# A change to a kernel

A Trainium2 kernel in raw Bass. Each change is traced through the code before it is run; then its result is given, and at the end why.

## The inputs

From the reference program:

~~~python
D_MODEL = 1024
BATCH = 1
SEQ = 256
DEPTH = 1
DEC_BATCH = 8
DEC_SEQ = 8
PAST_LEN = 2048
PAGE_SIZE = 128
D_MIX = D_MODEL
D_CONV = D_MIX // 2
D_HGRN = D_MIX - D_CONV
CONV_WIDTH = 3
CONV_GROUPS = 8
HGRN_EXPAND = 128
HGRN_HEADS = D_HGRN // HGRN_EXPAND
DK = HGRN_EXPAND
DV = D_HGRN // HGRN_HEADS
CHUNK = 64
N_EXPERTS = 32
TOP_K = 4
D_FF = D_MODEL
SWIGLU_LIMIT = 7.0
SWIGLU_ALPHA = 1.702
EPS = 1e-6
D_PROJ = 3 * D_CONV + 4 * D_HGRN
kernel_name = "hybrid_shortconv_hgrn2_moe_step"
_drawn_inputs = setup_inputs
def setup_inputs(seed: int = 0) -> dict:
    key = jax.random.key(seed)
    ks = jax.random.split(key, 24)
    nrm = lambda k, s, sc: jax.random.normal(k, s, jnp.float32) * sc
    return {
        "x_prompt": nrm(ks[0], (BATCH, SEQ, D_MODEL), 1.0),
        "x_sample": nrm(ks[1], (DEC_BATCH, DEC_SEQ, D_MODEL), 1.0),
        "state_conv": nrm(ks[2], (DEPTH, DEC_BATCH, CONV_WIDTH - 1, D_CONV), 1.0),
        "state_hgrn": nrm(ks[3], (DEPTH, DEC_BATCH, HGRN_HEADS, DK, DV), 0.3),
        "lb_logits": nrm(ks[4], (DEPTH + 1, D_HGRN), 0.5),
        "norm_mix_w": 1.0 + nrm(ks[5], (DEPTH, D_MODEL), 0.02),
        "w_in": nrm(ks[6], (DEPTH, D_MODEL, D_PROJ), D_MODEL ** -0.5),
        "conv_w": nrm(ks[7], (DEPTH, CONV_WIDTH, D_CONV), CONV_WIDTH ** -0.5),
        "conv_b": nrm(ks[8], (DEPTH, D_CONV), 0.01),
        "gnorm_w": 1.0 + nrm(ks[9], (DEPTH, D_HGRN), 0.02),
        "w_out": nrm(ks[10], (DEPTH, D_MIX, D_MODEL), D_MIX ** -0.5),
        "norm_ffn_w": 1.0 + nrm(ks[11], (DEPTH, D_MODEL), 0.02),
        "router_w": nrm(ks[12], (DEPTH, D_MODEL, N_EXPERTS), D_MODEL ** -0.5),
        "router_b": nrm(ks[13], (DEPTH, N_EXPERTS), 0.01),
        "w_gate": nrm(ks[14], (DEPTH, N_EXPERTS, D_MODEL, D_FF), D_MODEL ** -0.5),
        "b_gate": nrm(ks[15], (DEPTH, N_EXPERTS, D_FF), 0.01),
        "w_up": nrm(ks[16], (DEPTH, N_EXPERTS, D_MODEL, D_FF), D_MODEL ** -0.5),
        "b_up": nrm(ks[17], (DEPTH, N_EXPERTS, D_FF), 0.01),
        "w_down": nrm(ks[18], (DEPTH, N_EXPERTS, D_FF, D_MODEL), D_FF ** -0.5),
        "b_down": nrm(ks[19], (DEPTH, N_EXPERTS, D_MODEL), 0.01),
        "final_norm_w": 1.0 + nrm(ks[20], (D_MODEL,), 0.02),
    }
def setup_inputs(seed=0):
    import zlib
    import numpy as np
    out = dict(_drawn_inputs(seed))
    spreads = {}
    factors = {'b_gate': 8.0, 'b_up': 22.028, 'b_down': 8.0, 'final_norm_w': 8.622}
    for name, (base, spread) in spreads.items():
        noise = np.random.default_rng([zlib.crc32(name.encode()), seed]).standard_normal(out[name].shape)
        drawn = base * np.exp(spread * noise) if base else spread * noise
        out[name] = __import__('jax').numpy.asarray(drawn.astype(out[name].dtype))
    for name, factor in factors.items():
        out[name] = (out[name] * factor).astype(out[name].dtype)
    return out
~~~

## The kernel

This version passes the check below. Parts that the changes do not touch are left out, as marked.

~~~python
import concourse.bass as bass
from concourse import mybir
from contextlib import ExitStack
def hybrid_shortconv_hgrn2_moe_step(nc, A):
    f32, bf16, u8 = mybir.dt.float32, mybir.dt.bfloat16, mybir.dt.uint8
    i32, u32 = mybir.dt.int32, mybir.dt.uint32
    ALU, ACT, AX = mybir.AluOpType, mybir.ActivationFunctionType, mybir.AxisListType
    D = 1024
    KT = D // 128
    NP, NSEQ, LS = 256, 8, 8
    NT = NP + NSEQ * LS
    TOK = [(0, 128), (128, 128), (256, 64)]
    NH = 4
    E = 32
    SLOTS = 64
    ROUNDS = NT // SLOTS
    HALF = D // 2
    WIDE = [D, D, HALF]
    TOPK = 4
    LIMIT, ALPHA, EPS = 7.0, 1.702, 1e-6
# ... lines 21 to 24 left out
    LPE = 12
    MATS = 3 * E
    GROUP_AT = (8, 12, 0, 4, 16)
    NG_ = len(GROUP_AT)
    SLOTS_IN_RING = 4 * NG_
    FIRST = 2
# ... lines 31 to 41 stand in the diff
        special = (L_S0, L_S0 + 1, L_S0 + NR, L_S0 + NR + 1, L_BIAS, L_BIAS + 1)
        return 16 * sum(1 for q in range(L % NR, L + 1, NR) if q not in special)
# ... lines 44 to 60 left out
    LAST = [0, 6, 3]
# ... lines 62 to 66 left out
    with ctx:
        def sb(name, shape, dt=f32):
            return ctx.enter_context(nc.sbuf_tensor(name, shape, dt))
        def sem(name):
            return ctx.enter_context(nc.semaphore(name))
        ring = sb("ring", [128, SLOTS_IN_RING, 2048])
        x = sb("x", [128, 2 * D + HALF])
        R1 = sb("R1", [128, 5120])
        RT = sb("RT", [128, 2560])
        R4 = sb("R4", [128, 2656])
# ... lines 77 to 79 left out
        def view(region, at, pattern=None, **kw):
            n = 1
            for v in kw.pop("shape"):
                n *= v
            ap = region[:, at:at + n]
            return ap.rearrange(pattern, **kw) if pattern else ap
        xb = [x[:, 0:D], x[:, D:2 * D], x[:, 2 * D:2 * D + HALF]]
# ... lines 87 to 92 left out
        yout = view(R1, 0, "p (b d) -> p b d", shape=(3, D), b=3)
        junk2 = view(R1, 3072, shape=(D,))
# ... lines 95 to 106 left out
        h2f = view(RT, 0, "p (b d) -> p b d", shape=(2, D), b=2)
        kTok = view(R3, 1280, "p (n d) -> p n d", shape=(10, 128), n=10)
        stP = view(RT, 0, "p (h d) -> p h d", shape=(4, 128), h=4)
        tailT = view(RT, 512, shape=(512,))
# ... lines 111 to 125 stand in the diff
        roundStart = consts[:, 546:554]
        seqMask = consts[:, 554:562]
        expId = consts[:, 562:594]
        levMask = sb("levMask", [128, NLEV, 128], u8)
        fold = sb("fold", [128, 64])
        fours = sb("fours", [128, E])
        halfIota = sb("halfIota", [128, 4 * SLOTS])
        levMaskS = sc[:, 3, 384:432].bitcast(u8).rearrange("p (l t) -> p l t", l=3)
# ... lines 134 to 143 stand in the diff
        oml = sb("oml", [128, 4])
        epsT = sb("epsT", [128, 1])
        tail = sb("tail", [128, 4, 18])
        st = sb("st", [128, 24])
# ... lines 148 to 151 left out
        ex = sb("ex", [128, 3, 4])
        comb = sb("comb", [128, 3, E + 1])
        sel = sb("sel", [128, 3, E], bf16)
        posm = sb("posm", [128, 3, E + 1])
# ... lines 156 to 162 stand in the diff
        lateIn = [sem(f"late_in{g}") for g in range(NG_)]
        endIn = sem("end_in")
# ... lines 165 to 167 left out
        s0Out, stOut, tailOut, yOut = sem("s0_out"), sem("state_out"), sem("tail_out"), sem("y_out")
        parMM, histMM, xTMM, projMM, levMM, oMM = sem("par_mm"), sem("hist_mm"), sem("xT_mm"), sem("proj_mm"), sem("lev_mm"), sem("o_mm")
# ... lines 170 to 172 left out
        wUsed = sem("w_used")
        xgMM, gtMM, xgTMM, hidTMM, scatMM = sem("xg_mm"), sem("gt_mm"), sem("xgT_mm"), sem("hidT_mm"), sem("scat_mm")
# ... lines 175 to 180 left out
        sigDone, xgOut, gtOut, hidTOut = sem("sig_done"), sem("xg_out"), sem("gt_out"), sem("hidT_out")
        finSq, finRoot = sem("fin_sq"), sem("fin_root")
# ... lines 183 to 186 left out
                                                         sem("sel_done"), sem("pos_out"))
        h2Parts, roundsDone, histOut, epsOut, maskOut = (sem("h2_parts"), sem("rounds_done"), sem("hist_out"), sem("eps_out"),
# ... lines 189 to 196 stand in the diff
        busyOut = sem("busy_out")
        identIn, foldOut, foldMM, finFoldMM, earlyP = sem("ident_in"), sem("fold_out"), sem("fold_mm"), sem("fin_fold_mm"), sem("early_p")
        rwOut = sem("rw_out")
        lgPartMM, lgPartOut = sem("lg_part_mm"), sem("lg_part_out")
        vSelDone, s0Scaled, tailIn, biasDone, biasPart, biasRest, ehDone = (sem("vsel_done"), sem("s0_scaled"), sem("tail_in"),
# ... lines 202 to 215 left out
        START = 1
        def bank(h):
            return 2 + 2 * (h % 2) + h // 2
        def credit(eng, *sems):
            for s in sems:
# ... lines 221 to 229 stand in the diff
                        one_round(r)
                        close_round(r)
# ... lines 232 to 239 stand in the diff
        def _(sp):
            def load_matrix(i, e, m):
                g = i % NG_
                at = GROUP_AT[g]
                sp.dma_start(ring[:, at:at + 4, :].rearrange("p s n -> p (s n)"), w_exp[m][e]).then_inc(groupIn[g], 16)
                sp.sem_inc(lateIn[g], 16)
            def load_half(i, e, m, half):
                g = i % NG_
                at = GROUP_AT[g] + 2 * half
                sp.dma_start(ring[:, at:at + 2, :].rearrange("p s n -> p (s n)"),
                             w_exp[m][e, :, 4 * D * half:4 * D * half + 4 * D]).then_inc((groupIn, lateIn)[half][g], 16)
# ... lines 251 to 269 left out
            sp.dma_start(rw[:], A["router_w"][0].rearrange("(k p) e -> p k e", p=128)).then_inc(routerIn, 16)
            sp.dma_start(rb[:], A["router_b"][0].partition_broadcast(128)).then_inc(routerIn, 16)
            sp.wait_ge(projMM, load_done(L_BIAS + 1 - NR))
            for m in range(3):
                for part in range(4):
                    sp.dma_start(biasRaw[32 * part:32 * part + 32, D * m:D * m + D], b_exp[m]).then_inc(biasIn, 16)
            for c in range(4):
                sp.wait_ge(projMM, load_done(L_WOUT + c - NR))
                sp.dma_start(slot_k(L_WOUT + c, D), w_out[:, 2 * c:2 * c + 2, :]).then_inc(ringIn[(L_WOUT + c) % NR], 16)
# ... lines 279 to 299 stand in the diff
                    load_half(i, e, m, 0)
                    if i == MATS - 1:
                        sp.wait_ge(wUsed, used(3))
                        load_quarter(i, e, m, 2, lateIn[i % NG_])
                        sp.wait_ge(wUsed, used(4))
                        load_quarter(i, e, m, 3, endIn)
                    else:
                        sp.wait_ge(wUsed, used(4))
                        load_half(i, e, m, 1)
# ... lines 309 to 336 stand in the diff
            sp.wait_ge(tailOut, 32)
        @block.gpsimd
        def _(pool):
# ... lines 340 to 346 left out
            for p in range(2):
                pool.tensor_tensor(vSel[p], v[:, 2, 128 * p:128 * p + 128].unsqueeze(1).broadcast_to([128, 4, 128]),
                                   seqMask[:, 0:4].unsqueeze(2).broadcast_to([128, 4, 128]), ALU.mult).then_inc(vSelDone, 1)
# ... lines 350 to 354 left out
            def pick(value, par):
                pool.sem_inc(aloneP, 1)
                pool.tensor_copy(eh[:, par, :], expCol[:, value].broadcast_to([128, SLOTS])).then_inc(ehDone, 1)
            pool.wait_ge(tailIn, 1)
            def one_round(r):
                pool.wait_ge(ehDone, r * (E + 1) + START)
# ... lines 361 to 371 stand in the diff
            further_rounds(pool, one_round)
        @block.scalar
        def _(act):
            credit(act, sigDone, xgOut, gtOut, hidTOut, yHigh, yMid)
            act.dma_start(parRows[:], A["par_rows"]).then_inc(parIn, 16)
            act.dma_start(histRows[0:16, :], A["state_conv"][0].rearrange("b w c -> (b w) c")).then_inc(histIn, 16)
            act.wait_ge(epsOut, 1)
            act.activation(st[:, 22:23], epsT[:], ACT.Sqrt).then_inc(warm, 1)
            for b in range(3):
# ... lines 381 to 384 left out
                if b < 2:
                    act.wait_ge(ssqDone, b + 1)
                    total = st[:, b:b + 1]
# ... lines 388 to 479 left out
            def bring_table(func, n):
                act.wait_ge(warm, n)
                act.activation(st[:, 22:23], epsT[:], func).then_inc(warm, 1)
# ... lines 483 to 499 left out
            act.activation(tailT[0:18, :], ps[0:18, 7, :], ACT.Copy).then_inc(tailTOut, 1)
            act.wait_ge(tailTOut, 1)
            act.dma_start(A["new_conv_prompt"][0, 0], tailT[0:2, :]).then_inc(tailOut, 16)
# ... lines 503 to 559 stand in the diff
            def did(ins, s=step):
                ins.then_inc(s, 1)
                count[s.name] = count.get(s.name, 0) + 1
                return s, count[s.name]
            def need(*done):
# ... lines 565 to 571 stand in the diff
            did(dve.memset(u[:, :, 0:2], 0.0))
            did(dve.memset(comb[:], 0.0))
            did(dve.memset(posm[:], 0.0))
            did(dve.memset(lg[:], 0.0))
            def scale_rows(b):
                dve.wait_ge(rootDone, b + 1)
                need(did(dve.reciprocal(st[:, 6 + b:7 + b], st[:, 3 + b:4 + b])))
                TS(xs[b], xb[b], st[:, 6 + b:7 + b], None, ALU.mult).then_inc(scaleDone, 1)
            LB, CW, CB, GN, NM, NF, NG = 0, 8, 20, 24, 28, 36, 44
            def norm_columns(b):
                t0, n = TOK[b]
# ... lines 583 to 821 left out
            def one_round(r):
                p0, e0 = r * (E + 1), r * E
                def prepare(m, col):
                    dve.wait_ge(xgMM, m + START)
                    dve.wait_ge(gtMM, m + START)
                    for b in range(3):
                        ins = spread(b, col)
                    ins.then_inc(prep, 1)
                def keep_gates(m, col, par):
                    dve.tensor_copy(gates[:, par, :], comb[:, :, col].rearrange("p b o -> p (b o)")).then_inc(gatesDone, 1)
                def gathered(m):
                    dve.wait_ge(xgTMM, m + 1 + START)
                    TT(xgT.rearrange("p (c a s) -> p c a s", c=4, a=2),
# ... lines 835 to 846 stand in the diff
                    dve.wait_ge(yMid, e + START)
                    TT(yrest, ps[:, 2, :], ysb[0], ALU.subtract).then_inc(yRest, 1)
# ... lines 849 to 854 stand in the diff
                else:
                    count_rounds()
                gathered(p0)
                if isinstance(r, int):
                    weigh(0, 3)
                keep_gates(p0, slice(0, 1), buf(0))
                if isinstance(r, int):
# ... lines 862 to 920 stand in the diff
            pe.wait_ge(busyOut, 1)
# ... lines 922 to 928 stand in the diff
                return ins
            for b in range(3):
# ... lines 931 to 934 left out
                if b == 0:
                    pe.wait_ge(ssqDone, 3)
                    pe.wait_ge(foldOut, 1)
                    sum_halves(st[:, 2:3], ps[:, 7, 0:1]).then_inc(foldMM, 1)
# ... lines 939 to 1190 left out
            def one_round(r):
                p0, e0 = r * (E + 1), r * E
                def gather(m):
                    pe.wait_ge(prep, m + 1 + START)
                    pe.wait_ge(xgTOut, m + START)
                    if not isinstance(m, int) or m > 0:
                        gather_block(0)
                        gather_block(1)
                    gather_block(2).then_inc(xgMM, 1)
                def turn_gates(m):
                    pe.wait_ge(roundsDone, 1)
                    pe.wait_ge(prep, m + 1 + START)
                    pe.wait_ge(gtOut, m + START)
                    for b, (t0, n) in enumerate(TOK):
                        ins = MM(ps[:, 5, t0:t0 + n], P[0:n, b, :], identb[0:n, 0:n], start=True, stop=True)
                    ins.then_inc(gtMM, 1)
                def turn(m):
                    pe.wait_ge(xgOut, m + 1 + START)
# ... lines 1209 to 1233 stand in the diff
                    for k in range(KT):
                        if k == 0:
# ... lines 1236 to 1246 stand in the diff
                            if k // 2 < len(between):
                                between[k // 2]()
                def fourth(ap, c):
                    return ap.rearrange("p (q j) -> p j q", j=4)[:, c, :]
                half_c = lambda ap: (lambda k: ap[:, 128 * (k % 4) + 64 * (k // 4):128 * (k % 4) + 64 * (k // 4) + 64])
                gather(p0)
                turn_gates(p0)
                if isinstance(r, int):
                    stay_busy(1)
# ... lines 1256 to 1327 stand in the diff
        ("new_hgrn_sample", (1, 8, 4, 128, 128))]
def _constants():
    import numpy as np
# ... lines 1331 to 1339 left out
    return consts, np.ascontiguousarray(np.stack(lev, axis=1).astype(np.float32))
def kernel(**inputs):
# ... lines 1342 to 1344 left out
    nc = bacc.Bacc("TRN2", target_bir_lowering=False, num_devices=1, dynamic_dma_scratch_size=1024)
# ... lines 1346 to 1353 stand in the diff
    for n, shape in _OUT:
# ... lines 1355 to 1358 left out
~~~

## The check

Each version is built for the chip and then run in the instruction-level simulator with its race detector on. The run must end, and the outputs must be finite and agree with the reference within bounds. A version can fail by a data race, a semaphore race, a deadlock, NaN or inf, wrong values, a read of memory that it has not written, or a refusal by the build. The simulator fills memory that was never written with NaN and refuses most reads of bytes that still belong to an earlier tile.

## Change 1, to the kernel above

~~~diff
--- before.py
+++ after.py
@@ -31,11 +31,17 @@
     PER_LOOP = NG_
     LOOPS = (E - FIRST) // PER_LOOP
     ML = 3 * PER_LOOP
+    I_GATE, I_UP, I_DOWN = [0] + [3 * j - 1 for j in range(1, E)], [1] + [3 * j for j in range(1, E)], [3 * j + 4 for j in range(E - 1)] + [MATS - 1]
+    BEFORE_LOOP = I_GATE[FIRST]
     HALVES_TO, HALVES_FROM = 12, MATS - 12
+    def matrix_of(i):
+        for m, at in enumerate((I_GATE, I_UP, I_DOWN)):
+            if i in at:
+                return at.index(i), m
+    def used_after(at, j):
+        return 4 * (at[j] + 1)
     def buf(j):
-        return (0, 1, 0, 1, 2)[(j - FIRST) % PER_LOOP]
-    def buf_before(j):
-        return buf(j - 1) if j else buf(E - 1)
+        return j % PER_LOOP
     def loads_of(g):
         return len(range(g, MATS, NG_))
     def ring_value(L):
@@ -111,15 +117,19 @@
         x2T = view(R1, 3840, "p (k t) -> p k t", shape=(8, 128), k=8)
         lgPart = view(R1, 4864, shape=(128,))
         ga, gs, gu, xgs, xgT = [view(RT, 512 * n, shape=(512,)) for n in range(5)]
-        hidT, gt, hid, yrest = ga, gs, gu, xgs
+        gt, hid, yrest, yLast = gs, gu, xgs, xgT
+        hidT = view(R1, 3840, shape=(512,))
         ysb = R1[:, 4608:5120].bitcast(bf16).rearrange("p (s d) -> p s d", s=2)
         ysb = [ysb[:, 0, :], ysb[:, 1, :], R4[:, 2400:2656].bitcast(bf16)]
+        gates = view(R4, 1856, "p (n b) -> p n b", shape=(PER_LOOP, 3), n=PER_LOOP)
         cv = view(R4, 0, "p (c t) -> p c t", shape=(4, NT), c=4)
         u = view(R4, 1280, "p (c t) -> p c t", shape=(4, NT + 2 + 2 * NSEQ), c=4)
         junk = view(R4, 0, shape=(D,))
         bias3 = R4[:, 0:1536].bitcast(bf16).rearrange("p (m d) -> p m d", m=3)
         oh = view(R4, 1536, "p (b k e) -> p b k e", shape=(3, TOPK, E), b=3, k=TOPK)
-        PT = R4[:, 1920:2400].bitcast(bf16).rearrange("p (n t) -> p n t", n=3)
+        PT = [R4[:, at:at + NT // 2].bitcast(bf16) for at in (1920, 2080, 2240, 1536, 1696)]
+        fnwAll = ring[:, GROUP_AT[1], :]
+        fnw = [fnwAll[:, 0:D], fnwAll[:, 0:D], fnwAll[:, D:D + HALF]]
         consts = sb("consts", [128, 128 * 4 + 34 + 8 + 8 + 32])
         ident, tri, ones, iota2 = [consts[:, 128 * n:128 * n + 128] for n in range(4)]
         expCol = consts[:, 512:546]
@@ -134,10 +144,9 @@
         trib = sb("trib", [128, 128], bf16)
         onesb = sb("onesb", [128, 128], bf16)
         identb = sb("identb", [128, 128], bf16)
-        gates = sb("gates", [128, 3, 3])
         rw = sb("rw", [128, 8, E])
         rb = sb("rb", [128, E])
-        parRows = sb("parRows", [60, 128])
+        parRows = sb("parRows", [52, 128])
         par = sb("par", [128, 52])
         lbW = sb("lbW", [128, 5, 4])
         lb = sb("lb", [128, 4])
@@ -156,7 +165,8 @@
         cmax = sb("cmax", [128, 1])
         roundsT = sb("rounds", [128, 1], i32)
         P = sb("P", [128, 4, 2 * SLOTS], bf16)
-        eh = sb("eh", [128, 3, SLOTS], bf16)
+        eh = sb("eh", [128, PER_LOOP, SLOTS], bf16)
+        PTLast = sb("PTLast", [128, NT])
         ps = ctx.enter_context(nc.psum_tensor("ps", [128, 8, 512], f32))
         ringIn = [sem(f"ring_in{s}") for s in range(NR)]
         groupIn = [sem(f"group_in{g}") for g in range(NG_)]
@@ -189,8 +199,8 @@
                                                          sem("mask_out"))
         prep, gatesDone, aDone, uDone, tDone = sem("prep"), sem("gates_done"), sem("a_done"), sem("u_done"), sem("t_done")
         hidDone, xgTOut, accDone = sem("hid_done"), sem("xgT_out"), sem("acc_done")
-        posShift, moeDone, finDone, normed = sem("pos_shift"), sem("moe_done"), sem("fin_done"), sem("normed")
-        lastMM, fnwMM = sem("last_mm"), sem("fnw_mm")
+        posShift, finDone, normed = sem("pos_shift"), sem("fin_done"), sem("normed")
+        finScale, fnwIn, ptLastOut = sem("fin_scale"), sem("fnw_in"), sem("pt_last_out")
         yHigh, yRest, yMid, yLow = sem("y_high"), sem("y_rest"), sem("y_mid"), sem("y_low")
         aloneP, aloneV, aloneT = sem("alone_pool"), sem("alone_dve"), sem("alone_pe")
         warm = sem("warm")
@@ -221,9 +231,12 @@
                 eng.sem_inc(s, START)
         def count_of_rounds(eng):
             return eng.value_load(roundsT[0:1, :], min_val=1, max_val=ROUNDS)
-        def further_rounds(eng, one_round, close_round=lambda r: None, rounds=None):
+        def further_rounds(eng, one_round, close_round=lambda r: None, rounds=None, ending=lambda: None):
             rounds = count_of_rounds(eng) if rounds is None else rounds
-            with eng.If(rounds > 1):
+            with eng.If(rounds < 2):
+                ending()
+                eng.nop()
+            with eng.Else():
                 close_round(0)
                 with eng.Fori(1, ROUNDS) as r:
                     with eng.If(rounds > r):
@@ -232,8 +245,7 @@
                         eng.nop()
                     with eng.Else():
                         eng.nop()
-                eng.nop()
-            with eng.Else():
+                ending()
                 eng.nop()
         block = ctx.enter_context(nc.Block())
         @block.sync
@@ -279,21 +291,21 @@
             for i in range(2):
                 for before in range(GROUP_AT[i], GROUP_AT[i] + 4):
                     sp.wait_ge(projMM, load_done(before))
-                load_matrix(i, 0, i)
+                load_matrix(i, *matrix_of(i))
             sp.wait_ge(stSOut, NH)
             sp.dma_start(A["new_hgrn_sample"][0].rearrange("b h k v -> k (b h) v"), s0).then_inc(s0Out, 16)
             sp.wait_ge(mixDone, NH)
             sp.wait_ge(stSMM, 2)
             sp.wait_ge(vSelDone, 2)
-            load_half(4, 1, 1, 0)
+            load_half(4, *matrix_of(4), 0)
             sp.wait_ge(s0Out, 16)
             sp.wait_ge(biasDone, 1)
-            load_matrix(2, 0, 2)
+            load_matrix(2, *matrix_of(2))
             sp.wait_ge(woutMM, 3)
-            load_matrix(3, 1, 0)
-            load_half(4, 1, 1, 1)
+            load_matrix(3, *matrix_of(3))
+            load_half(4, *matrix_of(4), 1)
             for i in range(NG_, MATS):
-                e, m = i // 3, i % 3
+                e, m = matrix_of(i)
                 used = lambda n: 4 * (i - NG_) + n + START
                 if i < HALVES_TO or i >= HALVES_FROM:
                     sp.wait_ge(wUsed, used(2))
@@ -309,28 +321,36 @@
                 else:
                     sp.wait_ge(wUsed, used(4))
                     load_matrix(i, e, m)
-                if i % ML == 3 * FIRST - 1 and 3 * FIRST < i < MATS - 1:
-                    sp.sem_inc(endIn, 16)
             sp.wait_ge(roundsDone, 1)
+            NEXT = MATS - NG_ + 2
             def all_loads(r):
-                for i in range(3 * FIRST):
+                for i in range(BEFORE_LOOP):
                     sp.wait_ge(wUsed, r * (LPE * E) + 4 * max(0, i - NG_ + 1) + START)
-                    load_matrix(i, i // 3, i % 3)
+                    load_matrix(i, *matrix_of(i))
                 with sp.Fori(0, LOOPS) as it:
-                    for n in range(ML):
-                        i = 3 * FIRST + n
+                    for i in range(BEFORE_LOOP, BEFORE_LOOP + ML):
                         sp.wait_ge(wUsed, r * (LPE * E) + it * (4 * ML) + (4 * (i - NG_ + 1) + START))
-                        load_matrix(i, it * PER_LOOP + i // 3, i % 3)
-                    sp.sem_inc(endIn, 16)
-            further_rounds(sp, all_loads)
+                        j, m = matrix_of(i)
+                        load_matrix(i, it * PER_LOOP + j, m)
+                sp.wait_ge(wUsed, r * (LPE * E) + 4 * (MATS - NG_) + START)
+                load_matrix(MATS - 1, E - 1, 2)
+                sp.sem_inc(endIn, 16)
+                sp.wait_ge(wUsed, r * (LPE * E) + 4 * NEXT + START)
             yp = A["y_prompt"][0].rearrange("(b p) d -> b p d", p=128)
             ys = A["y_sample"].rearrange("s t d -> (s t) d")
-            for b in range(2):
-                sp.wait_ge(finDone, b + 1)
-                sp.dma_start(yp[b], yout[:, b, :]).then_inc(yOut, 16)
-            sp.wait_ge(finDone, 3)
-            for half in range(2):
-                sp.dma_start(ys[:, HALF * half:HALF * half + HALF], yout[64 * half:64 * half + 64, 2, 0:HALF]).then_inc(yOut, 16)
+            def outputs():
+                sp.wait_ge(wUsed, 4 * NEXT + START)
+                sp.dma_start(fnw[0], A["final_norm_w"].partition_broadcast(128)).then_inc(fnwIn, 16)
+                for half in range(2):
+                    w = A["final_norm_w"][HALF * half:HALF * half + HALF]
+                    sp.dma_start(fnw[2][64 * half:64 * half + 64], w.partition_broadcast(64)).then_inc(fnwIn, 16)
+                for b in range(2):
+                    sp.wait_ge(finDone, b + 1)
+                    sp.dma_start(yp[b], yout[:, b, :]).then_inc(yOut, 16)
+                sp.wait_ge(finDone, 3)
+                for half in range(2):
+                    sp.dma_start(ys[:, HALF * half:HALF * half + HALF], yout[64 * half:64 * half + 64, 2, 0:HALF]).then_inc(yOut, 16)
+            further_rounds(sp, all_loads, ending=outputs)
             sp.wait_ge(yOut, 64)
             sp.wait_ge(s0Out, 16)
             sp.wait_ge(stOut, 16)
@@ -361,11 +381,10 @@
                 pool.wait_ge(wUsed, r * (LPE * E) + START)
                 pick(slice(0, 1), buf(0))
                 for j in range(FIRST):
-                    pool.wait_ge(wUsed, r * (LPE * E) + LPE * j + START)
                     pick(slice(j + 1, j + 2), buf(j + 1))
                 with pool.Fori(0, LOOPS) as it:
                     for j in range(FIRST, FIRST + PER_LOOP):
-                        pool.wait_ge(wUsed, r * (LPE * E) + (it * (LPE * PER_LOOP) + LPE * j) + START)
+                        pool.wait_ge(wUsed, r * (LPE * E) + (it * (LPE * PER_LOOP) + used_after(I_GATE, j - 1)) + START)
                         pick(bass.ds(it * PER_LOOP + (j + 1), 1), buf(j + 1))
             one_round(0)
             pool.wait_ge(roundsDone, 1)
@@ -503,57 +522,76 @@
             act.dma_start(A["new_conv_sample"][0].rearrange("b w c -> (b w) c"), tailT[2:18, :]).then_inc(tailOut, 16)
             def one_round(r):
                 p0, e0 = r * (E + 1), r * E
-                def keep_rows(m, scattered):
+                def keep_rows(m, split):
                     act.wait_ge(xgMM, m + 1 + START)
                     act.wait_ge(xgTMM, m + START)
-                    act.wait_ge(yLow, scattered + START)
+                    act.wait_ge(yLow, split + START)
                     act.activation(xgs, ps[:, 3, :], ACT.Copy).then_inc(xgOut, 1)
                 def keep_slots(m, scattered, par):
                     act.wait_ge(gtMM, m + 1 + START)
                     act.wait_ge(scatMM, scattered + START)
-                    act.activation(PT[:, par, :], ps[:, 5, 0:NT], ACT.Copy).then_inc(gtOut, 1)
+                    act.activation(PT[par], ps[:, 5, 0:NT], ACT.Copy).then_inc(gtOut, 1)
+                def sigmoid(e):
+                    act.wait_ge(aDone, e + 1 + START)
+                    act.wait_ge(hidDone, e + START)
+                    act.activation(gs, ga, ACT.Sigmoid, scale=ALPHA).then_inc(sigDone, 1)
+                def keep_hidden(e):
+                    act.wait_ge(hidTMM, e + 1 + START)
+                    act.activation(hidT, ps[:, 4, :], ACT.Copy).then_inc(hidTOut, 1)
                 keep_rows(p0, e0)
                 keep_slots(p0, e0 * 3, buf(0))
                 if isinstance(r, int):
                     for b in range(3):
                         exps(b)
                     bring_table(ACT.Sigmoid, 2)
+                sigmoid(e0)
+                keep_rows(p0 + 1, e0)
+                keep_hidden(e0)
+                keep_slots(p0 + 1, e0 * 3, buf(1))
                 def experts(it, these):
                     for j in these:
                         e = e0 + (it * PER_LOOP + j)
                         m = p0 + (it * PER_LOOP + (j + 1))
-                        act.wait_ge(aDone, e + 1 + START)
-                        act.wait_ge(hidDone, e + START)
-                        act.activation(gs, ga, ACT.Sigmoid, scale=ALPHA).then_inc(sigDone, 1)
-                        keep_rows(m, e)
-                        act.wait_ge(hidTMM, e + 1 + START)
-                        act.wait_ge(wUsed, e * LPE + START)
-                        act.activation(hidT, ps[:, 4, :], ACT.Copy).then_inc(hidTOut, 1)
-                        keep_slots(m, e * 3 + 3, buf(j + 1))
-                        act.wait_ge(wUsed, e * LPE + LPE + START)
-                        act.wait_ge(scatMM, e * 3 + 3 + START)
+                        before = e0 + (it * PER_LOOP + (j - 1))
+                        sigmoid(e)
+                        keep_rows(m, before)
+                        keep_slots(m, before * 3, buf(j + 1))
+                        act.wait_ge(wUsed, r * (LPE * E) + it * (LPE * PER_LOOP) + used_after(I_DOWN, j - 1) + START)
+                        act.wait_ge(scatMM, before * 3 + START)
                         act.activation(ysb[0], ps[:, 2, :], ACT.Copy).then_inc(yHigh, 1)
-                        act.wait_ge(yRest, e + 1 + START)
+                        keep_hidden(e)
+                        act.wait_ge(yRest, before + 1 + START)
                         act.activation(ysb[1], yrest, ACT.Copy).then_inc(yMid, 1)
-                experts(0, range(FIRST))
+                experts(0, range(1, FIRST))
                 with act.Fori(0, LOOPS) as it:
                     experts(it, range(FIRST, FIRST + PER_LOOP))
+                act.wait_ge(gtOut, p0 + E + START)
+                act.wait_ge(scatMM, e0 * 3 + START)
+                act.activation(PTLast[:], PT[buf(E - 1)], ACT.Copy).then_inc(ptLastOut, 1)
+                act.wait_ge(wUsed, (r + 1) * (LPE * E) + START)
+                act.wait_ge(xgTOut, p0 + (E + 1) + START)
+                act.activation(yLast, ps[:, 2, :], ACT.Copy).then_inc(yHigh, 1)
+                act.sem_inc(yMid, 1)
+            def norms():
+                bring_table(ACT.Sqrt, 3)
+                for b in range(3):
+                    act.wait_ge(accDone, 3 * (E - 1) + b + 1 + START)
+                    if b:
+                        act.wait_ge(finSq, b)
+                    act.activation(junk2[:, 0:WIDE[b]], xb[b], ACT.Square, accum_out=st[:, b:b + 1]).then_inc(finSq, 1)
+                    if b < 2:
+                        act.wait_ge(finSq, b + 1)
+                        total = st[:, b:b + 1]
+                    else:
+                        act.wait_ge(finFoldMM, 1)
+                        total = ps[:, 5, 0:1]
+                    act.activation(st[:, 3 + b:4 + b], total, ACT.Sqrt, bias=epsT[:], scale=1.0 / D).then_inc(finRoot, 1)
+            def close_round(r):
+                act.wait_ge(accDone, (r + 1) * (3 * E) + START)
+                act.nop()
             one_round(0)
             act.wait_ge(roundsDone, 1)
-            further_rounds(act, one_round)
-            bring_table(ACT.Sqrt, 3)
-            for b in range(3):
-                act.wait_ge(moeDone, b + 1)
-                if b:
-                    act.wait_ge(finSq, b)
-                act.activation(junk2[:, 0:WIDE[b]], xb[b], ACT.Square, accum_out=st[:, b:b + 1]).then_inc(finSq, 1)
-                if b < 2:
-                    act.wait_ge(finSq, b + 1)
-                    total = st[:, b:b + 1]
-                else:
-                    act.wait_ge(finFoldMM, 1)
-                    total = ps[:, 3, 0:1]
-                act.activation(st[:, 3 + b:4 + b], total, ACT.Sqrt, bias=epsT[:], scale=1.0 / D).then_inc(finRoot, 1)
+            further_rounds(act, one_round, close_round, ending=norms)
         @block.vector
         def _(dve):
             count = {}
@@ -565,7 +603,6 @@
                 for s, n in done:
                     dve.wait_ge(s, n)
             credit(dve, posShift, prep, gatesDone, yRest, yLow, aDone, uDone, tDone, hidDone, xgTOut, accDone)
-            dve.sem_inc(accDone, 3)
             TT, TS, STT = dve.tensor_tensor, dve.tensor_scalar, dve.scalar_tensor_tensor
             did(dve.memset(epsT[:], EPS), epsOut)
             dve.memset(busy, 1.0).then_inc(busyOut, 1)
@@ -835,12 +872,12 @@
                        ps[:, 3, :].rearrange("p (c a s) -> p c a s", c=4, a=2),
                        par[:, NG:NG + 8].rearrange("p (a c) -> p c a", a=2).unsqueeze(3).broadcast_to([128, 4, 2, SLOTS]),
                        ALU.mult).then_inc(xgTOut, 1)
-                def add_rows(m0, e, par):
-                    dve.wait_ge(gatesDone, m0 + START)
+                def add_rows(m0, e, par, banks=(6, 6, 6)):
+                    dve.wait_ge(gatesDone, m0 + 1 + START)
                     for b in range(3):
                         dve.wait_ge(scatMM, e * 3 + (b + 1) + START)
                         dve.wait_ge(accDone, e * 3 + b + START)
-                        rows = ps[:, 6:8, :].rearrange("p a n -> p (a n)") if b < 2 else ps[:, 6, :]
+                        rows = ps[:, banks[b]:banks[b] + 2, :].rearrange("p a n -> p (a n)") if b < 2 else ps[:, banks[b], :]
                         STT(xb[b], rows, gates[:, par, b:b + 1], xb[b], ALU.mult, ALU.add).then_inc(accDone, 1)
                 def split_rows(e):
                     dve.wait_ge(yHigh, e + 1 + START)
@@ -849,6 +886,10 @@
                     dve.wait_ge(yMid, e + 1 + START)
                     dve.wait_ge(yRest, e + 1 + START)
                     TT(ysb[2], yrest, ysb[1], ALU.subtract).then_inc(yLow, 1)
+                if not isinstance(r, int):
+                    dve.wait_ge(prep, p0 + START)
+                    dve.sem_inc(aloneV, 1)
+                    TS(posm[:], posm[:], -float(SLOTS), None, ALU.add).then_inc(posShift, 1)
                 dve.wait_ge(posShift, r + START)
                 if not isinstance(r, int):
                     prepare(p0, slice(0, 1))
@@ -862,59 +903,54 @@
                     dve.wait_ge(tailOut, 32)
                     dve.wait_ge(roundsDone, 1)
                     rounds.append(count_of_rounds(dve))
+                def gate_up(e, m, col, j, used, rows=()):
+                    prepare(m, col)
+                    if rows:
+                        add_rows(*rows)
+                    dve.wait_ge(wUsed, used + used_after(I_GATE, j) + START)
+                    TS(ga, ps[:, 0, :], LIMIT, None, ALU.min).then_inc(aDone, 1)
+                    dve.wait_ge(aDone, e + 1 + START)
+                    dve.wait_ge(sigDone, e + 1 + START)
+                    TT(gt, ga, gs, ALU.mult).then_inc(tDone, 1)
+                    dve.wait_ge(wUsed, used + used_after(I_UP, j) + START)
+                    dve.wait_ge(hidTMM, e + START)
+                    TS(gu, ps[:, 1, :], LIMIT, -LIMIT, ALU.min, ALU.max).then_inc(uDone, 1)
+                    dve.wait_ge(tDone, e + 1 + START)
+                    dve.wait_ge(uDone, e + 1 + START)
+                    STT(hid, gu, 1.0, gt, ALU.add, ALU.mult).then_inc(hidDone, 1)
+                    keep_gates(m, col, buf(j + 1))
+                    gathered(m)
+                gate_up(e0, p0 + 1, slice(1, 2), 0, r * (LPE * E))
                 def experts(it, these):
                     for j in these:
                         e = e0 + (it * PER_LOOP + j)
                         m = p0 + (it * PER_LOOP + (j + 1))
                         col = slice(j + 1, j + 2) if isinstance(it, int) else bass.ds(it * PER_LOOP + (j + 1), 1)
-                        prepare(m, col)
-                        if not isinstance(e, int) or e > 0:
-                            add_rows(p0 + (it * PER_LOOP + j), e, buf_before(j))
-                        dve.wait_ge(wUsed, e * LPE + 4 + START)
-                        TS(ga, ps[:, 0, :], LIMIT, None, ALU.min).then_inc(aDone, 1)
-                        dve.wait_ge(aDone, e + 1 + START)
-                        dve.wait_ge(sigDone, e + 1 + START)
-                        TT(gt, ga, gs, ALU.mult).then_inc(tDone, 1)
-                        dve.wait_ge(wUsed, e * LPE + 8 + START)
-                        dve.wait_ge(hidTMM, e + START)
-                        TS(gu, ps[:, 1, :], LIMIT, -LIMIT, ALU.min, ALU.max).then_inc(uDone, 1)
-                        dve.wait_ge(tDone, e + 1 + START)
-                        dve.wait_ge(uDone, e + 1 + START)
-                        STT(hid, gu, 1.0, gt, ALU.add, ALU.mult).then_inc(hidDone, 1)
-                        dve.wait_ge(accDone, e * 3 + 3 + START)
-                        keep_gates(m, col, buf(j + 1))
-                        gathered(m)
-                        split_rows(e)
-                experts(0, range(FIRST))
+                        rows = (p0 + (it * PER_LOOP + (j - 2)), e0 + (it * PER_LOOP + (j - 2)), buf(j - 2)) if j > 1 else ()
+                        gate_up(e, m, col, j, r * (LPE * E) + it * (LPE * PER_LOOP), rows)
+                        split_rows(e0 + (it * PER_LOOP + (j - 1)))
+                experts(0, range(1, FIRST))
                 with dve.Fori(0, LOOPS) as it:
                     experts(it, range(FIRST, FIRST + PER_LOOP))
-                dve.wait_ge(prep, p0 + (E + 1) + START)
-                dve.sem_inc(aloneV, 1)
-                TS(posm[:], posm[:], -float(SLOTS), None, ALU.add).then_inc(posShift, 1)
-                dve.wait_ge(accDone, (e0 + E) * 3 + START)
-                dve.wait_ge(xgTOut, (r + 1) * (E + 1) + START)
-                dve.sem_inc(aloneV, 1)
+                add_rows(p0 + (E - 2), e0 + (E - 2), buf(E - 2))
+                dve.wait_ge(yHigh, e0 + E + START)
+                dve.sem_inc(yLow, 1)
+                dve.sem_inc(yRest, 1)
+                add_rows(p0 + (E - 1), e0 + (E - 1), buf(E - 1), LAST)
             rounds = []
             one_round(0)
-            further_rounds(dve, one_round, rounds=rounds[0])
-            def final_scale(b):
-                fnw = ps[:, 4:6, :].rearrange("p a n -> p (a n)") if b < 2 else ps[:, 2, :]
-                dve.wait_ge(finRoot, b + 1)
-                need(did(dve.reciprocal(st[:, 6 + b:7 + b], st[:, 3 + b:4 + b])))
-                STT(yout[:, b, 0:WIDE[b]], xb[b], st[:, 6 + b:7 + b], fnw, ALU.mult, ALU.mult).then_inc(finDone, 1)
-            for b in range(3):
-                dve.wait_ge(lastMM, b + 1)
-                rows = ps[:, LAST[b]:LAST[b] + 2, :].rearrange("p a n -> p (a n)") if b < 2 else ps[:, LAST[b], :]
-                STT(xb[b], rows, gates[:, buf(E - 1), b:b + 1], xb[b], ALU.mult, ALU.add).then_inc(moeDone, 1)
-            dve.wait_ge(moeDone, 3)
-            dve.wait_ge(fnwMM, 1)
-            for b in range(3):
-                final_scale(b)
+            def scales():
+                dve.wait_ge(fnwIn, 48)
+                for b in range(3):
+                    dve.wait_ge(finRoot, b + 1)
+                    dve.reciprocal(st[:, 6 + b:7 + b], st[:, 3 + b:4 + b]).then_inc(finScale, 1)
+                    dve.wait_ge(finScale, b + 1)
+                    STT(yout[:, b, 0:WIDE[b]], xb[b], st[:, 6 + b:7 + b], fnw[b], ALU.mult, ALU.mult).then_inc(finDone, 1)
+            further_rounds(dve, one_round, rounds=rounds[0], ending=scales)
         @block.tensor
         def _(pe):
             MM, TR = pe.matmul, pe.transpose
             credit(pe, wUsed, xgMM, gtMM, xgTMM, hidTMM, scatMM)
-            pe.sem_inc(scatMM, 3)
             def keep_busy(n):
                 for _ in range(n):
                     MM(ps[:, 1, :], busy[:, 0:128], busy[:, 128:640], start=True, stop=True)
@@ -922,7 +958,7 @@
             keep_busy(8)
             pe.wait_ge(identIn, 16)
             pe.wait_ge(parIn, 16)
-            TR(ps[:, 0, 0:52], parRows[0:52], ident[0:52, 0:52]).then_inc(parMM, 1)
+            TR(ps[:, 0, 0:52], parRows[:], ident[0:52, 0:52]).then_inc(parMM, 1)
             def sum_halves(column, out):
                 for half in range(2):
                     ins = MM(out[64 * half:64 * half + 64], fold[:], column, start=True, stop=True)
@@ -1209,25 +1245,28 @@
                     for c in range(4):
                         ins = TR(ps[:, 3, 128 * c:128 * c + 128], fourth(xgs, c), ident)
                     ins.then_inc(xgTMM, 1)
-                def scatter(b, e, par):
+                def scatter(b, e, m, par):
                     t0, n = TOK[b]
+                    if b == 0:
+                        pe.wait_ge(yLow, e + 1 + START)
+                        pe.wait_ge(yMid, e + 1 + START)
+                        pe.wait_ge(gtOut, m + 1 + START)
                     pe.wait_ge(accDone, e * 3 + b + START)
                     if n == 64:
                         pe.sem_inc(aloneT, 1)
                     for part in range(3):
                         for half in range(2):
                             to = ps[:, 6 + half, :] if b < 2 else ps[64 * half:64 * half + 64, 6, :]
-                            ins = MM(to, PT[64 * half:64 * half + 64, par, t0:t0 + n],
+                            ins = MM(to, PT[par][64 * half:64 * half + 64, t0:t0 + n],
                                      ysb[part][64 * half:64 * half + 64, :], start=(part == 0), stop=(part == 2))
                     ins.then_inc(scatMM, 1)
-                def product(mat, bank, lhs, e, it, j, between=(), operand=None):
+                def product(mat, lhs, i, it, par, between=(), operand=None):
                     shape, cols = (in_fours, half_of) if mat < 2 else (lambda ap: ap, lambda ap, half: ap[:, 512 * half:512 * half + 512])
                     for half in range(2):
-                        MM(shape(ps[64 * half:64 * half + 64, bank, :]), eh[:, buf(j), :], cols(bias3[:, mat, :], half),
+                        MM(shape(ps[64 * half:64 * half + 64, mat, :]), eh[:, par, :], cols(bias3[:, mat, :], half),
                            start=True, stop=False)
                     if operand:
                         pe.wait_ge(*operand)
-                    i = 3 * j + mat
                     g = i % NG_
                     at = GROUP_AT[g]
                     arrived = r * (16 * loads_of(g)) + it * (16 * ML // NG_) + 16 * (i // NG_) + 16
@@ -1236,11 +1275,11 @@
                             pe.wait_ge(groupIn[g], arrived)
                         if k == 4:
                             pe.wait_ge(lateIn[g], arrived)
-                        if k == 6 and i == 3 * (FIRST + PER_LOOP) - 1:
-                            pe.wait_ge(endIn, (r * LOOPS + it) * 16 + 16)
+                        if k == 6 and i == MATS - 1:
+                            pe.wait_ge(endIn, r * 16 + 16)
                         w = ring[:, at + k // 2, D * (k % 2):D * (k % 2) + D]
                         for half in range(2):
-                            ins = MM(shape(ps[64 * half:64 * half + 64, bank, :]), lhs(k), cols(w, half),
+                            ins = MM(shape(ps[64 * half:64 * half + 64, mat, :]), lhs(k), cols(w, half),
                                      start=False, stop=(k == KT - 1))
                         if k % 2:
                             ins.then_inc(wUsed, 1)
@@ -1256,72 +1295,67 @@
                 turn(p0)
                 if isinstance(r, int):
                     stay_busy(3)
+                def gate_up(e, m, j, it, between=()):
+                    pe.wait_ge(ehDone, m + 1 + START)
+                    pe.wait_ge(xgTOut, m + 1 + START)
+                    pe.wait_ge(aDone, e + START)
+                    product(0, half_c(xgT), I_GATE[j], it, buf(j), between)
+                    pe.wait_ge(uDone, e + START)
+                    product(1, half_c(xgT), I_UP[j], it, buf(j))
+                    gather(m + 1)
+                def down(e, j, it, between):
+                    pe.wait_ge(yRest, e + START)
+                    product(2, half_c(hidT), I_DOWN[j], it, buf(j), between, operand=(hidTOut, e + 1 + START))
+                def turn_hidden(e):
+                    pe.wait_ge(hidDone, e + 1 + START)
+                    pe.wait_ge(hidTOut, e + START)
+                    for c in range(4):
+                        ins = TR(ps[:, 4, 128 * c:128 * c + 128], fourth(hid, c), ident)
+                    ins.then_inc(hidTMM, 1)
+                gate_up(e0, p0, 0, 0)
+                turn_hidden(e0)
+                turn_gates(p0 + 1)
+                turn(p0 + 1)
                 def experts(it, these):
                     for j in these:
-                        e = e0 + (it * PER_LOOP + j)
-                        m0 = p0 + (it * PER_LOOP + j)
-                        m = p0 + (it * PER_LOOP + (j + 1))
-                        def scatter_before(b, e=e, m0=m0, j=j):
-                            if b == 0:
-                                pe.wait_ge(yLow, e + START)
-                                pe.wait_ge(yMid, e + START)
-                                pe.wait_ge(gtOut, m0 + START)
-                            scatter(b, e, buf_before(j))
-                        pe.wait_ge(ehDone, m + START)
-                        pe.wait_ge(xgTOut, m + START)
-                        pe.wait_ge(aDone, e + START)
-                        product(0, 0, half_c(xgT), e, it, j, [lambda: None] + [lambda b=b: scatter_before(b) for b in range(3)]
-                                if not isinstance(e, int) or e > 0 else [])
-                        pe.wait_ge(uDone, e + START)
-                        product(1, 1, half_c(xgT), e, it, j)
-                        gather(m)
-                        pe.wait_ge(hidDone, e + 1 + START)
-                        pe.wait_ge(hidTOut, e + START)
-                        for c in range(4):
-                            ins = TR(ps[:, 4, 128 * c:128 * c + 128], fourth(hid, c), ident)
-                        ins.then_inc(hidTMM, 1)
-                        turn_gates(m)
-                        turn(m)
-                        pe.wait_ge(yRest, e + START)
-                        product(2, 2, half_c(hidT), e, it, j, operand=(hidTOut, e + 1 + START))
-                experts(0, range(FIRST))
+                        e, m = e0 + (it * PER_LOOP + j), p0 + (it * PER_LOOP + j)
+                        before = e0 + (it * PER_LOOP + (j - 1))
+                        after = p0 + (it * PER_LOOP + (j + 1))
+                        e2, m2 = e0 + (it * PER_LOOP + (j - 2)), p0 + (it * PER_LOOP + (j - 2))
+                        gate_up(e, m, j, it, [lambda: None] + [lambda b=b: scatter(b, e2, m2, buf(j - 2)) for b in range(3)] if j > 1 else [])
+                        down(before, j - 1, it, [lambda: turn_gates(after), lambda: turn(after)])
+                        turn_hidden(e)
+                experts(0, range(1, FIRST))
                 with pe.Fori(0, LOOPS) as it:
                     experts(it, range(FIRST, FIRST + PER_LOOP))
+                down(e0 + (E - 1), E - 1, 0, [lambda b=b: scatter(b, e0 + (E - 2), p0 + (E - 2), buf(E - 2)) for b in range(3)])
+                pe.wait_ge(ptLastOut, r + 1)
+                pe.wait_ge(yHigh, e0 + E + START)
+                pe.wait_ge(xgTOut, p0 + (E + 1) + START)
+                for b, (t0, n) in enumerate(TOK):
+                    if b == 1:
+                        pe.wait_ge(accDone, (e0 + (E - 1)) * 3 + START)
+                    for half in range(2):
+                        to = ps[:, LAST[b] + half, :] if b < 2 else ps[64 * half:64 * half + 64, LAST[b], :]
+                        ins = MM(to, PTLast[64 * half:64 * half + 64, t0:t0 + n], yLast[64 * half:64 * half + 64, :],
+                                 start=True, stop=True)
+                    ins.then_inc(scatMM, 1)
             def close_round(r):
                 p0, e0 = r * (E + 1), r * E
                 pe.wait_ge(yMid, e0 + E + START)
-                pe.wait_ge(yLow, e0 + E + START)
+                pe.wait_ge(yRest, e0 + E + START)
                 pe.wait_ge(accDone, (e0 + E) * 3 + START)
-                pe.wait_ge(xgTOut, p0 + (E + 1) + START)
                 pe.wait_ge(gtOut, p0 + (E + 1) + START)
                 pe.sem_inc(aloneT, 1)
+            def fold_final():
+                pe.wait_ge(gtOut, (E + 1) + START)
+                pe.wait_ge(finSq, 3)
+                sum_halves(st[:, 2:3], ps[:, 5, 0:1]).then_inc(finFoldMM, 1)
             one_round(0)
             pe.wait_ge(roundsDone, 1)
-            further_rounds(pe, one_round, close_round)
-            pe.wait_ge(accDone, E * 3 + START)
-            pe.wait_ge(xgTOut, (E + 1) + START)
-            pe.wait_ge(gtOut, (E + 1) + START)
-            for part, ready in enumerate((yHigh, yMid, yLow)):
-                pe.wait_ge(ready, E + START)
-                for b, (t0, n) in enumerate(TOK):
-                    for half in range(2):
-                        to = ps[:, LAST[b] + half, :] if b < 2 else ps[64 * half:64 * half + 64, LAST[b], :]
-                        ins = MM(to, PT[64 * half:64 * half + 64, buf(E - 1), t0:t0 + n],
-                                 ysb[part][64 * half:64 * half + 64, :], start=(part == 0), stop=(part == 2))
-                    if part == 2:
-                        ins.then_inc(lastMM, 1)
-            FN = 52
-            for k in range(D // 128):
-                row = ident[0:FN + 8, FN + k:FN + k + 1]
-                at = 128 * (k % 4)
-                MM(ps[:, 4 + k // 4, at:at + 128], row.broadcast_to([FN + 8, 128]), parRows[:], start=True, stop=True)
-                half = slice(64 * (k // 4), 64 * (k // 4) + 64)
-                ins = MM(ps[half, 2, at:at + 128], row.broadcast_to([FN + 8, 64]), parRows[:], start=True, stop=True)
-            ins.then_inc(fnwMM, 1)
-            pe.wait_ge(finSq, 3)
-            sum_halves(st[:, 2:3], ps[:, 3, 0:1]).then_inc(finFoldMM, 1)
+            further_rounds(pe, one_round, close_round, ending=fold_final)
 _IN = ["x_prompt", "x_sample", "state_conv", "state_hgrn", "w_in", "w_out", "router_w", "router_b", "w_gate", "b_gate",
-       "w_up", "b_up", "w_down", "b_down"]
+       "w_up", "b_up", "w_down", "b_down", "final_norm_w"]
 _ROWS = ["lb_logits", "conv_w", "conv_b", "gnorm_w", "norm_mix_w", "norm_ffn_w"]
 _OUT = [("y_prompt", (1, 256, 1024)), ("y_sample", (8, 8, 1024)), ("new_conv_prompt", (1, 1, 2, 512)),
         ("new_hgrn_prompt", (1, 1, 4, 128, 128)), ("new_conv_sample", (1, 8, 2, 512)),
@@ -1346,8 +1380,7 @@
     arrays = {n: np.ascontiguousarray(inputs[n]) for n in _IN}
     arrays["par_rows"] = np.concatenate([np.ascontiguousarray(inputs[n]).reshape(-1, 128) for n in _ROWS])
     fours = np.ascontiguousarray(inputs["norm_ffn_w"]).reshape(128, 2, 4).transpose(1, 2, 0).reshape(8, 128)
-    last = np.ascontiguousarray(inputs["final_norm_w"]).reshape(8, 128)
-    arrays["par_rows"] = np.concatenate([arrays["par_rows"], fours, last])
+    arrays["par_rows"] = np.concatenate([arrays["par_rows"], fours])
     arrays["consts"], arrays["lev_mask"] = _constants()
     aps = {n: nc.dram_tensor("in_" + n, a.shape, mybir.dt.from_np(a.dtype), kind="ExternalInput").ap()
            for n, a in arrays.items()}
~~~

### Trace

1. The hunks, in order.
 - Constants: `I_GATE`, `I_UP`, `I_DOWN` give a software-pipelined matrix order; `BEFORE_LOOP = I_GATE[2]` = 5; `buf(j) = j % 5`.
 - Views: `hidT` moves to R1 3840..4351; `gates` to R4 1856..1870; `PT` becomes five R4 slices; `fnw` lies in ring slots 12..15; `yLast` is `xgT`.
 - Allocations: `parRows` 52 rows, `eh` five deep, `PTLast` added.
 - Semaphores: `moeDone`, `lastMM`, `fnwMM` go; `finScale`, `fnwIn`, `ptLastOut` come.
 - `further_rounds` gains `ending` in both branches.
 - sync: load order, `endIn`, final weights and outputs.
 - gpsimd: `pick` waits.
 - scalar, vector, tensor: down(j-1) runs after gate/up(j), scatter(j-2) during gate(j), and the last expert is scattered in one fp32 pass.
 - Inputs: `final_norm_w` becomes a DRAM input.

2. Matrix order. I_GATE = 0,2,5,8..92; I_UP = 1,3,6..93; I_DOWN = 4,7,10..94,95. For j=30: 3*30+4 = 94; j=31: 95. Every index 0..95 appears once: 0,1,2,3,4,5,6,7. PE issues gate0, up0, gate1, up1, down0, gate2, up2, down1, matching. `used_after(I_GATE,0)`=4, `I_UP` 8, and `used_after(I_DOWN, 0)`=20. Ring group `g = i % 5`, and a loop of 5 experts spans 15 matrices, so g repeats.

3. Loop bounds. E-FIRST=30, LOOPS=6, ML=15. For j=2..6 the loop uses gate 5..17, up 6..18, down(j-1) 7..19: i = 5..19, all 15. The last trip adds 75: 80..94. Then down(31) with i = 95. `arrived` for it=0, i=95: 16*19+16 = 320, g=0, with `loads_of(0)` = len(0,5..95) = 20, so 320 is the twentieth load. It closes.

4. `endIn` and halves in round 0. For i=95, half 0 goes to `groupIn[0]`, quarter 2 to `lateIn[0]`, quarter 3 to `endIn`: 16. The PE waits `r*16+16`=16 at k==6. Before, endIn counted once per loop; the removed `sem_inc(endIn)` matches the removed loop test. In later rounds `load_matrix` precedes `sem_inc(endIn,16)` and groupIn is waited at k=0. Closed.

5. `load_half(4, *matrix_of(4), 0)`: its signature is `(i,e,m,half)`; matrix_of(4) gives (0,2), legal. Loads 2 and 3 are expert 1's gate and up, groups 2 and 3 at slots 0..3 and 4..7; group 4 is slots 16..19. Slot use is unchanged from the passing order because only the contents differ.

6. Who scatters with which `buf`? Python `(j-2)%5`: experts j-2 use buffer (j-2)%5, and loop period 5 keeps it. `PT[par]` for m is written by `keep_slots(m, before*3, buf(j+1))`, which overwrites what expert j-4 used. It waits `scatMM >= before*3 + START` = all scatters through expert j-2. Scatter j-2 is issued during gate j, before turn_gates(j+1). No cycle, since gate j precedes.

7. Does `eh[buf(j+1)]` overwrite a live one? It last served expert j-4. Pool waits `used_after(I_GATE, j-1)` ; gate(j-1) follows down(j-3) in PE order, after down(j-4). Product's bias matmuls for down(j-4) precede. Before the loop: eh 0,1,2 are written freely in round 0. In a later round the wait `r*384+START` covers all. Closed.

8. `gates[buf(j+1)]` last belonged to expert j-4; add_rows(j-2) is in program order on DVE, so add_rows(j-4) came earlier. But does completion order hold? add_rows(j-2) waits `accDone >= (j-2)*3+b+START`, which covers j-4. The wait `gatesDone >= m0+1+START` with m0 = p0+j-2 covers the gate write for expert j-2. Good.

9. Memory overlaps in R4. bias3 0..1535; PT slices are 160 words: 1920..2079, 2080..2239, 2240..2399, 1536..1695, 1696..1855; gates 1856..1870; ysb[2] 2400..2655. `oh` spans 1536..1919 (384). PT[3], PT[4] and gates overlay `oh`. PT[3] is first written at j=2. Gates is written at `keep_gates(p0, ...)`, after `count_rounds()`/`weigh(0,3)`. Does anything read `oh` after gates column 0 is written? `oh` [3,4,32]: gates sits in its last block (b=2, k=2..3). Its readers are in the omitted routing lines; `weigh(0, 3)` runs just before `keep_gates` on DVE, and a stale reader could only be there. With comb required for keep_gates, the comb write consumes `oh`; it is ordered through comb's own dependencies, whose lines are left out. An instruction reading `oh` whose result reaches comb must finish before `keep_gates` can be right, provided comb is waited for.

10. `hidT` at R1 3840..4351 overlays `x2T` (3840..4863), and ysb[0..1] are 4608..5119. x2T is read by the router's matmuls, in omitted lines, long before hidT; logits feed comb and prep, and prep gates the first gather. `yout` is R1 0..3071 and junk2 3072..4095, overlapping hidT 3840..4095! junk2 is written in `norms()` using widths D for b=0,1. hidT's last reader is down(31); norms waits `accDone >= 3*31+1+START`, which follows scatter(31) on PE, itself after `yHigh` from the complete wUsed. Ordered. In the forecast round structure `norms` runs only after the last round.

11. Scalar queue: trip e=1: sigmoid(1) waits aDone ≥ 3 (e+1+START), hidDone ≥ 2. keep_rows(2, split=0): yLow≥1 (credit is 1). keep_slots(2, scattered 0). Then ysb0 for expert 0 waits wUsed≥21. ysb[0] reuse waits scatMM≥before*3+START, so scatter(before-1) done. keep_hidden(1) waits hidTMM≥3. PE: down(0), then turn_hidden(1). DVE for split_rows(0) waits yHigh≥2, after gathered(2), which waits xgTMM from turn(2), run between parts of down(0). turn(2) needs xgOut from keep_rows(2), which waits xgMM from gather(2), issued at the end of gate_up(1). gather(2) waits prep from DVE's gate_up(1), first. No cycle. In down(0), `hidTOut >= 2` was raised by keep_hidden(0). Good.

12. Is hidT overwritten while down reads? keep_hidden(1) waits hidTMM ≥ 3; turn_hidden(1) is issued after down(0), and the Trainium skill's TensorE page states matmuls complete in program order. Closed. Bank 4's transpose waits hidTOut≥e+START. `hid` and `xgs`, `yrest`: hid=gu (1024..1535), yrest=xgs (1536..2047). keep_rows(m) overwrites xgs=yrest: waits yLow for `before`, here e-1 with count `split+START` = splits through e-2. At that moment split(e-2) has been finished. ysb[1] Copy of yrest by ACT is earlier on the queue and yLow waits yMid. Then yRest(e-1) writes xgs while turn(m) reads it: DVE's gathered(m) waits xgTMM first. Good. ps bank 2: down(j) waits `yRest>=e+START`, reading ps2 done; yHigh read precedes via split. For the call `down(before, ...)`, e=before, so yRest≥before+START. Good.

13. gt = gs (512..1023): written by `TT(gt, ga, gs)`; sigmoid(e) waits hidDone(e-1). Fine. `hid`=gu overwrite waits hidTMM≥e+START. ga overwritten by TS after prepare, with sigDone(e-1) and tDone observed. gu and hid each wait. xgT overwritten by gathered(m): readers are gate/up(j) matmuls; gathered waits xgTMM(m+1), turned after up(j). Good.

14. The end. yLast = xgT, written by ACT after wUsed full and `xgTOut >= p0+33+START`: gathered(32) runs in gate_up(31) because col = slice(32,33), comb width 33. The matmul in fp32 reads PTLast × yLast. `ptLastOut >= r+1` has no credit: correct. `act.wait_ge(gtOut, p0+E+START)` precedes, and PT[buf(31)=1] was last written by m=31; m=32 goes to buf 2. PTLast reuse waits scatMM≥e0*3+1.

15. Bank LAST = [0,6,3]: b=0 banks 0,1; b=1 banks 6,7 after accDone 3*31; b=2 bank 3. Bank 0/1 readers: PE down(31) needs hidTOut; uDone for gate 31 finished since hid was produced. Bank 3: gathered(32) waited by xgTOut. `add_rows` b=2 waits scatMM then reads bank 3. In `norms`, `ps[:,5,0:1]` follows gtOut≥34. Good. LAST's b=1 bank pair `banks[b]:+2` = 6:8.

16. Final credits: DVE adds yLow, yRest; ACT adds yMid through `act.sem_inc(yMid, 1)`. yMid: expert 31 gives 33. Semaphore race question: `dve.wait_ge(yHigh, e0+E+START)` then `sem_inc(yLow)` and `sem_inc(yRest)` happen on the sequencer; the prior yLow/yRest incrementers are DVE's own split TTs; DVE itself waits for the last yRest one, but not for the last yLow one. yLow(30): PE's scatter(30) waits yLow≥32, in down(31); yHigh(31) requires wUsed full, after that. So both are ordered. yMid likewise: act waits wUsed full, after scatter(30) waited yMid≥32. Good.

17. accDone's removed `sem_inc(accDone, 3)` and `scatMM, 3` go with e-indexing shifting to expert e: scatter(0) waits accDone≥b+1, credit 1. Good. `add_rows` waits accDone e*3+b+START, scatMM e*3+b+1+START. Good. `posShift`: `dve.wait_ge(posShift, r+START)`: r=0 credit 1; r≥1, shift adds one before. Whether other engines wait posShift is not printed in the diff.

18. Final weights: `fnw` in ring slots 12..15, group 1, last load i=91 (91%5=1). NEXT = 96-5+2 = 93: wUsed≥4*93+1 means matrices 0..92 used, so 91 is done. In later rounds the wait is on cumulative wUsed `r*384+372+1`, then ending waits a lower value, already met. fnw[0] uses 12, lower half; `fnwAll = ring[:,12,:]`: 2048 words, fnw[2] at 1024..1535. DMA ranges are disjoint; fnwIn 16+32=48. DVE waits 48. Closed. `final_norm_w` arrives by `_IN` with shape (1024).

19. Branch structure: `with eng.If(rounds < 2): ... with eng.Else(): ` replaces `rounds > 1`. pool passes no ending. Inside the branch the DVE uses `finScale` counts 1,2,3 once only. ACT close_round waits accDone before next round. In the ending, norms waits accDone ≥ 94+b with later rounds already met trivially? accDone for r≥1 would be passed early, but further rounds finish with close_round only between rounds. For rounds of 5 slots with 64 slots per expert and 320 tokens, top-4 of 32 averages 40 per expert; whether some expert exceeds 64 depends on inputs. In the multi-round branch, after the final round `close_round(r)` follows `one_round(r)` inside the Fori, so ACT waits the round's full accDone. Closed.

20. DVE xgT/yLast in close: next round's gathered(p0) overwrites xgT while PE's last scatter reads: add_rows(31) waited scatMM before. Good.

21. Space: eh adds 2*64*2=256 B, PTLast 1280 B; gates frees 36 B. Growth is 1500 B; `gates` gone. The total cannot be formed from the print. Ring is 20*8192=163840 B; x 10240, R1 20480, RT 10240, R4 10624 give 215424 B, and with R3, sc and the rest unseen, a limit close by is likely: 224 KiB = 229376 less 1024 scratch leaves 228352. Consts add 2376, levMask 128*NLEV, fold 256, fours 128, halfIota 1024, P 1024, small trib/onesb/identb 768, rw 1024, rb 128, comb/posm 792, lbW, par and parRows 512 give about 224 KB decimal. New: eh 640, PTLast 1280. R3 and sc may be views of the ring; the remainder is not provable.

22. Nothing printed fails. The riskiest access is gates and PT[3..4] over `oh`, closed as far as comb's consumption shows; second are space and unprinted waits. Race on `PT[3]`: ACT writes it after gtMM, which needs prep(3), after routing on DVE. The forecast is a pass.

Verdict before the run: it passes the check (chance of passing: 68 in 100).

### Result

The version passed the check.

## Why change 1 passed

A near version failed with a data race:

~~~text
RaceCondition: Single-core race (core 0)
READ(eh) without proper synchronization with prior op WRITE(eh) which is Pool instruction #14, but this READ is only synchronized with Pool instructions through #13.
Prior Instruction I-644 :  PL TensorCopy out=[dt.bfloat16@eh_set:[[320, 128], [1, 64]]] in=[dt.float32@consts_set+512:[[594, 128], [0, 64]]]  update:S[eh_done]++1
Current Instruction I-4005 :  PE Matmult wait:S[a_done]>=1 out=[dt.float32@ps_set:[[4096, 64], [1, 512]]] in=[dt.bfloat16@R4_set:[[5312, 128], [8, 128], [1, 4]], dt.bfloat16@eh_set:[[320, 128], [1, 64]]] start_tensor_calc=True stop_tensor_calc=False tile_size=(128, 64) tile_position=(0, 0) 
~~~

From that version to this one:

~~~diff
--- before.py
+++ after.py
@@ -571,5 +571,5 @@
                 act.wait_ge(wUsed, (r + 1) * (LPE * E) + START)
                 act.wait_ge(xgTOut, p0 + (E + 1) + START)
-                act.activation(yLast[:, 0:256], ps[:, 2, 0:256], ACT.Copy).then_inc(yHigh, 1)
+                act.activation(yLast, ps[:, 2, :], ACT.Copy).then_inc(yHigh, 1)
                 act.sem_inc(yMid, 1)
             def norms():
@@ -934,7 +934,6 @@
                     experts(it, range(FIRST, FIRST + PER_LOOP))
                 add_rows(p0 + (E - 2), e0 + (E - 2), buf(E - 2))
-                dve.wait_ge(wUsed, (r + 1) * (LPE * E) + START)
-                dve.wait_ge(xgTOut, p0 + (E + 1) + START)
-                dve.tensor_copy(yLast[:, 256:512], ps[:, 2, 256:512]).then_inc(yLow, 1)
+                dve.wait_ge(yHigh, e0 + E + START)
+                dve.sem_inc(yLow, 1)
                 dve.sem_inc(yRest, 1)
                 add_rows(p0 + (E - 1), e0 + (E - 1), buf(E - 1), LAST)
@@ -1298,6 +1297,6 @@
                     stay_busy(3)
                 def gate_up(e, m, j, it, between=()):
-                    pe.wait_ge(ehDone, m + START)
-                    pe.wait_ge(xgTOut, m + START)
+                    pe.wait_ge(ehDone, m + 1 + START)
+                    pe.wait_ge(xgTOut, m + 1 + START)
                     pe.wait_ge(aDone, e + START)
                     product(0, half_c(xgT), I_GATE[j], it, buf(j), between)
@@ -1333,5 +1332,4 @@
                 pe.wait_ge(ptLastOut, r + 1)
                 pe.wait_ge(yHigh, e0 + E + START)
-                pe.wait_ge(yLow, e0 + E + START)
                 pe.wait_ge(xgTOut, p0 + (E + 1) + START)
                 for b, (t0, n) in enumerate(TOK):
~~~

The place that could most easily have broken is the PE's first use of `eh` and `xgT` for an expert. In the old loop `m` was `p0 + (it * PER_LOOP + (j + 1))`, so `pe.wait_ge(ehDone, m + START)` already asked for expert j's own pick. In the new `gate_up(e, m, j, it, ...)` on the PE, `m` is `p0 + j`, the expert itself. The pick for expert j is number m+1 above the credit `START = 1`, so the count needed is m + 1 + START. This version has `pe.wait_ge(ehDone, m + 1 + START)` and `pe.wait_ge(xgTOut, m + 1 + START)`.

The near version waited for `m + START`. For `gate_up(e0, p0, 0, 0)` in round 0 that is 1, which the credit alone meets. Its bias matmul could then read `eh[:, 0, :]` before the first pick. The message names that pair: PE matmult I-4005, with `a_done>=1` (e = 0), reading `eh` at offset 0, against Pool TensorCopy I-644, "only synchronized with Pool instructions through #13" while the write is #14. `xgT` carried the same off-by-one; no run shows it separately. The rule comes from the code's counts and the message.

On a chip. No chip run of this version is shown, and a pass in the simulator leaves that open.

The trace in hindsight. The forecast was right. No step tested the deciding wait: step 7 treats only the overwrite of `eh`, and step 13 only that of `xgT`; whether the PE's reads follow the writes for the same expert was left untested. Steps 6 to 8, 11 to 13 and 18 close other real risks.

Step 9: gates at "k=2..3"; words 1856..1870 are offsets 64..78 of the last block, so k=2 only. Step 14: "col = slice(32, 33)"; the loop uses `bass.ds(it * PER_LOOP + (j + 1), 1)`. Step 19: "accDone ≥ 94+b"; 3*31+b+1+1 is 95+b. Its "rounds of 5 slots" should be up to five rounds of 64 slots, and its "close_round only between rounds" is undone by its own later sentence: `close_round(r)` follows every `one_round(r)` in the `Fori`. Steps 1 and 18: `fnw` in "ring slots 12..15"; `fnwAll = ring[:, GROUP_AT[1], :]` is slot 12 alone.

Steps 9, 10, 17 and 21 rested on left-out lines. The pass settles the space doubt of step 21 for the build and the `oh` overlay of step 9 for the simulator's run.

To carry over. When a loop is re-pipelined and an index passed to a helper shifts by one expert, recompute each wait that uses it for the first trip, and, where the wait is for data written for that same expert, check that the opening credit alone cannot meet it.
